# A change to a kernel

A Trainium2 kernel in raw Bass. Each change is traced through the code before it is run; then its result is given, and at the end why.

## The inputs

From the reference program:

~~~python
D_MODEL = 1024
BATCH = 1
SEQ = 256
DEPTH = 2
D_PLE = 256
HEAD_DIM = 64
FOX_WIDTH = D_MODEL // 2
FOX_HEADS = FOX_WIDTH // HEAD_DIM
HGRN_WIDTH = D_MODEL // 2
HGRN_HEADS = HGRN_WIDTH // HEAD_DIM
HGRN_KEY_DIM = HEAD_DIM
HGRN_VAL_DIM = HEAD_DIM
D_MIX = FOX_WIDTH + HGRN_WIDTH
IN_SPLIT_SIZES = (FOX_WIDTH, FOX_WIDTH, FOX_WIDTH, FOX_HEADS, HGRN_WIDTH, HGRN_WIDTH, HGRN_WIDTH, HGRN_WIDTH)
D_IN = sum(IN_SPLIT_SIZES)
IN_SPLIT_IDX = tuple(int(v) for v in np.cumsum(IN_SPLIT_SIZES)[:-1])
Q_BLOCK = 128
CHUNK = 64
D_FF = 2816
N_EXPERTS = 8
TOP_K = 2
D_EXPERT = 3584
N_DENSE = (DEPTH + 1) // 2
N_MOE = DEPTH // 2
EPS = 1e-6
kernel_name = "hybrid_fox_hgrn2_moe_ple_trunk"
_drawn_inputs = setup_inputs
def setup_inputs(seed: int = 0) -> dict:
    key = jax.random.key(seed)
    ks = jax.random.split(key, 21)
    def nrm(k, shape, scale):
        return jax.random.normal(k, shape, jnp.float32) * scale
    def gain(k, shape):
        return 1.0 + nrm(k, shape, 0.02)
    return {
        'x': nrm(ks[0], (BATCH, SEQ, D_MODEL), 1.0),
        'p': nrm(ks[1], (DEPTH, BATCH, SEQ, D_PLE), 1.0),
        'w_in': nrm(ks[2], (DEPTH, D_MODEL, D_IN), D_MODEL ** -0.5),
        'fox_gate_bias': 2.0 + nrm(ks[3], (DEPTH, FOX_HEADS), 0.5),
        'fox_out_gain': gain(ks[4], (DEPTH, FOX_WIDTH)),
        'hgrn_lb_logits': nrm(ks[5], (DEPTH, HGRN_WIDTH), 0.1),
        'hgrn_out_gain': gain(ks[6], (DEPTH, HGRN_WIDTH)),
        'w_out': nrm(ks[7], (DEPTH, D_MIX, D_MODEL), D_MIX ** -0.5),
        'mix_norm_gain': gain(ks[8], (DEPTH, D_MODEL)),
        'ffn_norm_gain': gain(ks[9], (DEPTH, D_MODEL)),
        'ple_norm_gain': gain(ks[10], (DEPTH, D_MODEL)),
        'w_ffn_gate': nrm(ks[11], (N_DENSE, D_MODEL, D_FF), D_MODEL ** -0.5),
        'w_ffn_up': nrm(ks[12], (N_DENSE, D_MODEL, D_FF), D_MODEL ** -0.5),
        'w_ffn_down': nrm(ks[13], (N_DENSE, D_FF, D_MODEL), D_FF ** -0.5),
        'w_router': nrm(ks[14], (N_MOE, D_MODEL, N_EXPERTS), D_MODEL ** -0.5),
        'w_exp_gate': nrm(ks[15], (N_MOE, N_EXPERTS, D_MODEL, D_EXPERT), D_MODEL ** -0.5),
        'w_exp_up': nrm(ks[16], (N_MOE, N_EXPERTS, D_MODEL, D_EXPERT), D_MODEL ** -0.5),
        'w_exp_down': nrm(ks[17], (N_MOE, N_EXPERTS, D_EXPERT, D_MODEL), D_EXPERT ** -0.5),
        'w_ple': nrm(ks[18], (DEPTH, D_PLE, D_MODEL), D_PLE ** -0.5),
        'w_ple_gate': nrm(ks[19], (DEPTH, D_MODEL, D_MODEL), D_MODEL ** -0.5),
        'final_norm_gain': gain(ks[20], (D_MODEL,)),
    }
def setup_inputs(seed=0):
    import zlib
    import numpy as np
    out = dict(_drawn_inputs(seed))
    spreads = {}
    factors = {'hgrn_out_gain': 4.846,
     'ple_norm_gain': 40.115,
     'final_norm_gain': 25.621,
     'ffn_norm_gain': 2.877,
     'fox_out_gain': 2.723}
    for name, (base, spread) in spreads.items():
        noise = np.random.default_rng([zlib.crc32(name.encode()), seed]).standard_normal(out[name].shape)
        drawn = base * np.exp(spread * noise) if base else spread * noise
        out[name] = __import__('jax').numpy.asarray(drawn.astype(out[name].dtype))
    for name, factor in factors.items():
        out[name] = (out[name] * factor).astype(out[name].dtype)
    return out
~~~

## The kernel

This version passes the check below. Parts that the changes do not touch are left out, as marked.

~~~python
from contextlib import ExitStack
import concourse.bass as bass
from concourse import mybir
P = 128
DEPTH = 2
SEQ = 256
TT = SEQ // P
D = 1024
KT = D // P
DPLE = 256
PKT = DPLE // P
HD = 64
NH = 8
W = NH * HD
NP = NH // 2
DIN = 7 * W + NH
DFF = 2816
NE = 8
DEX = 3584
NC = 512
HALF = KT // 2
CHUNK = HALF * NC
RAW = 7
# ... lines 24 to 28 left out
FIELDS = 7
ITEMS = NE + OVER
# ... lines 31 to 46 left out
ROW_NORM = lambda k: (k % 3) * DEPTH * KT + (k // 3) * KT
# ... lines 48 to 82 left out
TURN_NORM = [0, 2, 3, 4, 6, 7]
TURN_MIX = [1, 5]
MOE_NORM = 4
# ... lines 86 to 93 left out
def trunk(nc, x, p, w_in, fox_gate_bias, fox_out_gain, hgrn_lb_logits, hgrn_out_gain, w_out,
# ... lines 95 to 97 left out
    with ctx:
        def sb(name, shape, dt=F32):
            return ctx.enter_context(nc.sbuf_tensor(name, shape, dt))
        def sem(name):
            return ctx.enter_context(nc.semaphore(name))
        def sems(name, n):
            return [sem(f"{name}{i}") for i in range(n)]
        raw_at = (nc.sbuf_base + 31) // 32 * 32
        raw = sb("raw", [P, RAW, CHUNK])
# ... lines 107 to 109 left out
        un = sb("un", [P, TT, D])
        uTh = sb("uTh", [P, KT, SEQ], F32R)
        uTl = sb("uTl", [P, KT, SEQ], F32R)
        hTr_at = (nc.sbuf_base + 31) // 32 * 32
        hTr = sb("hTr", [P, 2, TT * NC], F32R)
# ... lines 115 to 118 left out
        vec = sb("vec", [P, P])
        rows = sb("rows", [P, P])
        ident = sb("ident", [P, P])
        masks = sb("masks", [P, NL, P])
        causal = sb("causal", [P, P])
        before = sb("before", [P, P])
# ... lines 125 to 129 left out
        bias = sb("bias", [P, DEPTH])
        wr = sb("wr", [P, KT, NE])
        iota = sb("iota", [P, P])
# ... lines 133 to 136 left out
        negc = sb("negc", [P, SEQ])
        fgt_at = (nc.sbuf_base + 31) // 32 * 32
        fgt = sb("fgt", [P, 2, SEQ])
        negr = nc.alloc_sbuf_tensor_at("negr", [P, 2, SEQ], F32R, offset=fgt_at)
        eps = sb("eps", [P, 1])
        small_fg = [fgt[:, i, :] for i in range(2)]
# ... lines 143 to 171 left out
        uT = region(10240, KT, SEQ)
# ... lines 173 to 175 left out
        def rounded(name, at, *shape):
            return nc.alloc_sbuf_tensor_at(name, [P, *shape], F32R, offset=work_at + 4 * at)
# ... lines 178 to 184 left out
        sel = region(2048, TT, P)
        xg = region(4096, D)
# ... lines 187 to 192 stand in the diff
        exhT = [[hTr[:, i, r * NC:(r + 1) * NC].rearrange("p (c n) -> p c n", c=4) for i in range(2)] for r in range(2)]
        fgain = region(9216, D)
        fout = region(1024, TT, D)
        psum = [ctx.enter_context(nc.psum_tensor(f"bank{i}", [P, NC], F32)) for i in range(8)]
        def bank(b, *shape):
            if len(shape) == 2:
                return psum[b][:, 0:shape[0] * shape[1]].rearrange("p (a b) -> p a b", a=shape[0])
            return psum[b][:, :]
        at = [0]
        tok = nc.dram_tensor("tok", [SEQ, D], F32).ap()
# ... lines 203 to 207 left out
        ssq, ms, ry, rt = stat(TT), stat(TT), stat(TT), stat(TT)
# ... lines 209 to 214 left out
        logit, top, topf = stat(2 * NE), stat(2 * NE), stat(2 * NE)
# ... lines 216 to 218 left out
        gdiff, gexp, g1, g2 = stat(TT), stat(TT), stat(TT), stat(TT)
        table = stat(FIELDS * NE).rearrange("p (a b) -> p a b", a=FIELDS)
        tprod = small[:, heads_at:heads_at + FIELDS * NE].rearrange("p (a b) -> p a b", a=FIELDS)
        items = stat(FIELDS * (ITEMS + 1)).rearrange("p (a b) -> p a b", a=FIELDS)
        over, nover, hot = stat(NE), stat(NE), stat(NE)
        iitem = stat(6)
# ... lines 225 to 231 left out
        lo_ready = sem("lo_ready")
        gainrow_in = sem("gainrow_in")
        tok_in, xg_in, scattered = sem("tok_in"), sem("xg_in"), sem("scattered")
        pool_turn = sem("pool_turn")
        yb_in = sems("yb_in", TT)
# ... lines 237 to 239 left out
        x_in = sems("x_in", TT)
# ... lines 241 to 243 left out
        wfg_in = sems("wfg_in", DEPTH)
        p_in = sems("p_in", DEPTH)
# ... lines 246 to 250 left out
        rows_known = sem("rows_known")
# ... lines 252 to 254 left out
        dchain = sem("dchain")
# ... lines 256 to 259 left out
        un_ready = sem("un_ready")
        uT_psum = sem("uT_psum")
        tmp_ready = sem("tmp_ready")
        uh_ready = sem("uh_ready")
        uT_ready = sem("uT_ready")
        first_out = sems("first_out", DEPTH)
        first_down = sem("first_down")
# ... lines 267 to 281 stand in the diff
        probs_ready = sems("probs_ready", DEPTH)
        pT_psum = sems("pT_psum", DEPTH)
        pT_ready = sems("pT_ready", DEPTH)
        hgrn_o = sems("hgrn_o", DEPTH)
        fox_o = sems("fox_o", DEPTH)
        hsq, hms, hln, hry = (sems(n, DEPTH) for n in ("hsq", "hms", "hln", "hry"))
        mix_ready = sems("mix_ready", DEPTH)
        ffsil, ffh_ready, ffT_ps, ffT_hi, ffT_ready = (sem(n) for n in ("ffsil", "ffh_ready", "ffT_ps", "ffT_hi", "ffT_ready"))
# ... lines 290 to 295 stand in the diff
        y_ready, hacc, mchain = (sem(n) for n in ("y_ready", "hacc", "mchain"))
        out_ready = sem("out_ready")
        part_sq, part_ms, last_gate = sem("part_sq"), sem("part_ms"), sem("last_gate")
        def rows_of(w2, k0, nk, c0, n):
            return w2[k0 * P:(k0 + nk) * P, c0:c0 + n].rearrange("(k p) n -> p k n", p=P)
# ... lines 301 to 452 left out
        def _(act):
# ... lines 454 to 466 left out
            def norm(k, t):
                nc.scalar.activation(un[:, t, :], h[:, t, :], ACT.Square, accum_out=ssq[:, t:t + 1]).then_inc(sq_done, 1)
                act.wait_ge(sq_done, k * TT + t + 1)
                nc.scalar.activation(ry[:, t:t + 1], ssq[:, t:t + 1], ACT.Sqrt, bias=eps[:, :], scale=1.0 / D).then_inc(ry_ready, 1)
# ... lines 471 to 479 left out
            def hi(n, i):
                s = NSTATIC + n
                act.wait_ge(*exp_filled(n, i))
                act.wait_ge(consumed, i * EXP_LOADS + (s - SPLIT + 1))
                nc.scalar.activation(whi[:, s % SPLIT, :], raw[:, s % RAW, :], ACT.Copy).then_inc(hi_a, 1)
# ... lines 485 to 489 left out
            def unit_exp(l, u):
# ... lines 491 to 495 left out
                for i, hd in enumerate(heads):
                    c = t * NH + hd
                    nc.scalar.activation(probs[u % 2][:, i * n:(i + 1) * n], bank(SBANK[u])[:, i * n:(i + 1) * n], ACT.Exp,
                                         bias=nmax[:, c:c + 1], accum_out=rsum[:, c:c + 1]).then_inc(probs_ready[l], 1)
            def pT_out(l, u):
                act.wait_ge(pT_psum[l], u + 1)
                nc.scalar.activation(probsT[u], bank(SBANK[u], 4, P), ACT.Copy).then_inc(pT_ready[l], 1)
# ... lines 503 to 505 left out
            def head_root(l, j):
                c = slice(j * NH, (j + 1) * NH)
                act.wait_ge(hms[l], j + 1)
                nc.scalar.activation(hy[:, c], hm[:, c], ACT.Ln).then_inc(hln[l], 1)
                act.wait_ge(hln[l], j + 1)
                nc.scalar.activation(hy[:, c], hy[:, c], ACT.Exp, scale=-0.5).then_inc(hry[l], 1)
            def head_hi(l, j):
                half, t = 1 - j // 2, j % 2
                act.wait_ge(tmp_ready, 4 * TURN_MIX[l] + j + 1)
                s = (slice(None), slice(4 * half, 4 * half + 4), slice(t * P, (t + 1) * P))
                nc.scalar.activation(uTh[s], uT[s], ACT.Copy).then_inc(uh_ready, 1)
            def mixer(l):
# ... lines 518 to 533 left out
                nc.scalar.preload_act_table_set("natural_log_exp_and_others")
                if l == 0:
# ... lines 536 to 550 stand in the diff
                        out_of(to[:, 2 * c:2 * c + 2, :], bank(u % 4, 2, SEQ), ACT.Copy, scale, consumed, first + u)
                        hi_upto(first + u + (4 if j == 0 and c == 0 else 5))
                for par in range(2):
                    act.wait_ge(lev[l], 2 * (STEPS - 1) + par + 1)
                    nc.scalar.activation(cross[:, par::2, :], bank(step_bank(STEPS - 1) + par, NP, P), ACT.Copy).then_inc(cross_ready[l], 1)
# ... lines 556 to 580 left out
                if l == 1:
                    act.dma_start(gainrow, ffn_norm_gain[1].rearrange("(a d) -> a d", a=1).to_broadcast([P, D])).then_inc(gainrow_in, 16)
# ... lines 583 to 595 left out
            def p_hi(l):
                act.wait_ge(pT_ps[l], 1)
                nc.scalar.activation(pT[0][:, :, :], bank(P_BANK[l], PKT, SEQ), ACT.Copy).then_inc(pT_hi[l], 1)
# ... lines 599 to 659 left out
            act.wait_ge(h_ready[2], 4)
# ... lines 661 to 668 left out
            act.wait_ge(h_ready[3], 2)
# ... lines 670 to 676 left out
            act.wait_ge(h_ready[3], 4)
# ... lines 678 to 680 left out
            def tokens_hi(i, q):
                act.wait_ge(xT_ps, i * 2 + (q + 1))
                nc.scalar.activation(uTeh[:, 4 * q:4 * q + 4, :], bank(TOKENS[q], 4, P), ACT.Copy).then_inc(euh_ready, 1)
            def last_hi(t):
                for q in range(2):
                    act.wait_ge(uT_psum, 4 * TURN_NORM[5] + 2 * t + q + 1)
                    s = slice(t * P, (t + 1) * P)
                    nc.scalar.activation(uTh[:, 4 * q:4 * q + 4, s], bank(4 + 2 * t + q, 4, P), ACT.Copy).then_inc(uh_ready, 1)
            def y_out(i):
                act.wait_ge(consumed, i * EXP_LOADS + (NSTATIC + EXP_LOADS))
# ... lines 691 to 717 stand in the diff
            def item(i, ahead):
                for n, (kind, r, hf) in enumerate(EXP_ORDER):
# ... lines 720 to 772 left out
        def _(dve):
            V = nc.vector
            chain = [0]
            def link(ins):
                chain[0] += 1
                ins.then_inc(dchain, 1)
                dve.wait_ge(dchain, chain[0])
# ... lines 780 to 785 left out
            def lo_part(n):
                return V.tensor_tensor(wlo[:, n % RAW, :], raw[:, n % RAW, :], whi[:, n % SPLIT, :].bitcast(F32),
                                       ALU.subtract).then_inc(lo_ready, 1)
# ... lines 789 to 793 left out
            def lo(n, i):
                dve.wait_ge(hi_a, i * EXP_LOADS + (NSTATIC + n + 1))
                lo_part(NSTATIC + n)
            def norm_root(k, t):
                c = slice(t, t + 1)
                dve.wait_ge(sq_done, k * TT + t + 1)
                V.tensor_scalar(ms[:, c], ssq[:, c], 1.0 / D, EPS, ALU.mult, ALU.add).then_inc(dchain, 1)
# ... lines 801 to 805 left out
            def norm(k, t):
                norm_root(k, t)
                normed(t)
            def normed(t):
                V.tensor_scalar(un[:, t, :], h[:, t, :], ry[:, t:t + 1], rt[:, t:t + 1], ALU.mult, ALU.mult).then_inc(un_ready, 1)
            def norm_gained(k, t, rows_in):
                norm_root(k, t)
# ... lines 813 to 822 stand in the diff
            def gained(turn, t, row):
                for q in range(2):
                    dve.wait_ge(uT_psum, 4 * turn + 2 * t + q + 1)
                    g = vec[:, row[q]:row[q] + 4].unsqueeze(2).to_broadcast([P, 4, P])
                    V.tensor_tensor(uT[:, 4 * q:4 * q + 4, t * P:(t + 1) * P], bank(4 + 2 * t + q, 4, P), g,
                                    ALU.mult).then_inc(tmp_ready, 1)
            def gains_rest(turn, t):
                for q in range(2):
                    s = (slice(None), slice(4 * q, 4 * q + 4), slice(t * P, (t + 1) * P))
                    dve.wait_ge(uh_ready, split_before(turn) + 2 * t + q + 1)
                    V.tensor_tensor(uTl[s], uT[s], uTh[s].bitcast(F32), ALU.subtract).then_inc(uT_ready, 1)
            def norm_rows(k):
                return [ROW_NORM(k), ROW_NORM(k) + 4]
            top2 = top.rearrange("p (t e) -> p t e", t=TT)
# ... lines 837 to 842 left out
            def rows_to_put(i):
# ... lines 844 to 848 left out
                V.scalar_tensor_tensor(put_row, row_sb, -2.0, unused, ALU.add, ALU.add).then_inc(put_ready, 1)
# ... lines 850 to 852 left out
            def choose_slots():
                for t in range(TT):
                    V.tensor_scalar(sel[:, t, :], iota[:, :], iitem[:, t:t + 1], None, ALU.is_equal).then_inc(sel_ready, 1)
# ... lines 856 to 862 stand in the diff
                V.tensor_scalar(oh1[:, c], iota[:, 0:NE], topf[:, t * NE:t * NE + 1], None, ALU.is_equal).then_inc(dchain, 1)
                chain[0] += 1
                link(V.tensor_scalar(oh2[:, c], iota[:, 0:NE], topf[:, t * NE + 1:t * NE + 2], None, ALU.is_equal))
            def add_to_h(t, n, of, ready):
                hv_ = h[:, t, n * NC:(n + 1) * NC]
                V.tensor_tensor(hv_, of, hv_, ALU.add).then_inc(ready, 1)
# ... lines 869 to 878 left out
            def mixer(l):
# ... lines 880 to 882 left out
                if l == 1:
                    for m in range(NP):
                        V.tensor_scalar(fT[:, m, :], fT[:, m, :], oml[:, l, m:m + 1], lb[:, l, m:m + 1], ALU.mult, ALU.add).then_inc(dchain, 1)
                        chain[0] += 1
                    for m in range(NP):
# ... lines 888 to 894 stand in the diff
                link(V.tensor_scalar(small_fg[0], bank(2)[:, 0:SEQ], bias[:, l:l + 1], None, ALU.add))
                link(V.tensor_scalar(small_fg[1], small_fg[0], -1.0, None, ALU.mult))
                V.tensor_tensor(small_fg[1], small_fg[1], small_fg[0], ALU.min).then_inc(fg_abs[l], 1)
# ... lines 898 to 901 left out
                lo_upto(first + 6)
# ... lines 903 to 909 stand in the diff
                def unit_max(u):
# ... lines 911 to 914 left out
                    cm = causal[:, :].unsqueeze(1).to_broadcast([P, len(heads), P])
# ... lines 916 to 927 left out
                def take(s):
# ... lines 929 to 931 left out
                    for par in range(2):
# ... lines 933 to 936 left out
                        else:
# ... lines 938 to 942 left out
                            of = bank(b + par)[:, 0:TT * NP * HD].rearrange("p (a b m) -> p a b m", a=TT * NP, m=m)
                            V.copy_predicated(to, mask, of).then_inc(lev_d[l], 1)
                def mean_square(j):
# ... lines 946 to 948 left out
                    if j >= 2:
# ... lines 950 to 952 left out
                        V.tensor_tensor(hm[:, c], hm[:, c], ht[:, c], ALU.add).then_inc(hms[l], 1)
                    else:
                        V.tensor_scalar(hm[:, c], hm[:, c], EPS, None, ALU.add).then_inc(hms[l], 1)
# ... lines 956 to 972 left out
                def head_gained(j):
                    half, t = 1 - j // 2, j % 2
                    row = (ROW_FOX if half == 0 else ROW_HGRN) + l * NP
                    dve.wait_ge(uT_psum, 4 * TURN_MIX[l] + j + 1)
                    g = vec[:, row:row + 4].unsqueeze(2).to_broadcast([P, 4, P])
                    V.tensor_tensor(uT[head_part(j)], bank((FOX_BANK if half == 0 else HGRN_BANK)[t], 4, P), g, ALU.mult).then_inc(tmp_ready, 1)
                def head_rest(j):
                    s = head_part(j)
# ... lines 981 to 988 stand in the diff
                if l == 0:
# ... lines 990 to 1044 left out
            def p_lo(l):
                dve.wait_ge(pT_hi[l], 1)
                V.tensor_tensor(pT[1][:, :, :], bank(P_BANK[l], PKT, SEQ), pT[0][:, :, :].bitcast(F32), ALU.subtract).then_inc(pT_rd[l], 1)
# ... lines 1048 to 1111 left out
            for t in range(TT):
                dve.wait_ge(ffT_hi, 2 * (FFR - 1) + t + 1)
                V.tensor_tensor(lastT[1][:, t, :, :], bank(2 + t, 4, P)[:, 0:2, :], lastT[0][:, t, :, :].bitcast(F32),
                                ALU.subtract).then_inc(ffT_ready, 1)
# ... lines 1116 to 1133 left out
            norm(3, 0)
            gains(TURN_NORM[3], 0, norm_rows(3))
            add_ple(0, 1, 0)
            lo_upto(pe0 + 6)
            add_ple(0, 1, 1)
# ... lines 1139 to 1167 stand in the diff
                chain[0] += 1
            dve.wait_ge(ranks, 1)
            dve.wait_ge(sel_count, 2)
            dve.wait_ge(dchain, chain[0])
# ... lines 1172 to 1181 stand in the diff
            V.tensor_copy(iitem[:, 0:4], table[:, 0:4, 0]).then_inc(first_rows, 1)
            def tokens_lo(i, q):
# ... lines 1184 to 1191 stand in the diff
                link(V.tensor_scalar(g1, gexp, 1.0, None, ALU.add))
                link(V.reciprocal(g1, g1))
                link(V.tensor_tensor(g2, gexp, g1, ALU.mult))
            def gates_of_tile(t):
                c = slice(t * NE, (t + 1) * NE)
                link(V.tensor_scalar(table[:, 4 + t, :], oh1[:, c], g1[:, t:t + 1], None, ALU.mult))
# ... lines 1198 to 1203 left out
            def table_piece(n):
# ... lines 1205 to 1214 left out
                elif n == OVER_AT + OVER:
                    link(V.tensor_scalar(items[:, 0:2, NE:ITEMS], items[:, 0:2, NE:ITEMS], -float(P), None, ALU.add))
                    V.tensor_copy(item_expert[:, 0:ITEMS], items[:, FIELDS - 1, 0:ITEMS]).then_inc(table_ready, 1)
            def select(i):
                V.tensor_scalar(iitem.unsqueeze(2), items[:, 0:6, bass.ds(i, 1)], 1.0, None, ALU.mult).then_inc(mchain, 1)
# ... lines 1220 to 1293 left out
            V.scalar_tensor_tensor(fout[:, 0, :], h[:, 0, :], ry[:, 0:1], fgain, ALU.mult, ALU.mult).then_inc(out_ready, 1)
            def gained_out(c0, n):
                V.tensor_tensor(fout[:, 1, c0:c0 + n], h[:, 1, c0:c0 + n], fgain[:, c0:c0 + n], ALU.mult).then_inc(dchain, 1)
                chain[0] += 1
            add_ple(1, 1, 0)
            dve.wait_ge(h_ready[6], 3)
            gained_out(0, NC)
            for j, (c0, n) in enumerate(LAST_PARTS):
# ... lines 1302 to 1304 left out
                V.tensor_tensor(h[:, 1, s], h[:, 1, s], prod[:, 1, s], ALU.add).then_inc(h_ready[6], 1)
                if j == 0:
                    dve.wait_ge(part_sq, 2)
                    link(V.tensor_tensor(ms_part, ssq_part[:, 0:1], ssq_part[:, 1:2], ALU.add))
                    V.tensor_scalar(ms_part, ms_part, 1.0 / D, EPS, ALU.mult, ALU.add).then_inc(part_ms, 1)
                dve.wait_ge(h_ready[6], 4 + j)
# ... lines 1311 to 1318 left out
            for c0 in (0, NC):
                v = fout[:, 1, c0:c0 + NC]
                V.tensor_scalar(v, v, ry[:, 1:2], rt[:, 1:2], ALU.mult, ALU.mult).then_inc(out_ready, 1)
        @block.tensor
        def _(pe):
            T = nc.tensor
# ... lines 1325 to 1334 stand in the diff
                T.matmul(o, sth, mvl, start=False, stop=False)
                return T.matmul(o, stl, mvh, start=False, stop=stop)
# ... lines 1337 to 1353 left out
            def mixer(l):
                unit = [0]
                def begin():
# ... lines 1357 to 1359 left out
                    elif u == 6:
                        pe.wait_ge(fg_abs[l], 1)
# ... lines 1362 to 1376 left out
                def quarter(name, b, t, hf):
# ... lines 1378 to 1380 left out
                    elif hf == 1:
                        last.then_inc(tile0_in[l], 1)
                def forget(c0, n):
                    pe.wait_ge(wfg_in[l], 32)
# ... lines 1385 to 1391 stand in the diff
                        pe.wait_ge(proj_a[l], 6)
                        if l == 1:
                            pe.wait_ge(key_ready, 1)
                    elif s >= 2:
# ... lines 1396 to 1418 left out
                def pair_logits(i):
                    if i == 0:
                        pe.wait_ge(consts, CONSTS)
                        pe.wait_ge(negc_ready[l], 1)
                        pe.wait_ge(proj_a[l], 10)
# ... lines 1424 to 1430 stand in the diff
                    t, _, some = UNITS[u0]
# ... lines 1432 to 1591 left out
                out_part(0, 0, 0)
                head_turn(3)
# ... lines 1594 to 1600 stand in the diff
                for t in range(TT):
                    for k in range(PKT):
                        last = T.transpose(bank(P_BANK[l], PKT, SEQ)[:, k, t * P:(t + 1) * P], pn[:, t, k * P:(k + 1) * P], ident[:, :])
                last.then_inc(pT_ps[l], 1)
# ... lines 1605 to 1614 left out
            def gated(l, chunk_in, turn_next):
# ... lines 1616 to 1624 left out
                for n, hf in QUARTERS[:2] if l == 1 else QUARTERS:
                    one_tile(bank(6 + n), chunk_in(1 + 2 * n + hf), 1, hf, HALF).then_inc(consumed, 1)
# ... lines 1627 to 1630 left out
            T.transpose(bank(0)[:, 0:GAINS], rows[0:GAINS, :], ident[0:GAINS, 0:GAINS]).then_inc(vec_T, 1)
# ... lines 1632 to 1703 left out
            pe.wait_ge(pT_rd[0], 1)
            for t in range(TT):
                embed(0, arrived(PLE0[0]), t)
            gated(0, lambda k: arrived(PLE0[k]), lambda: norm(3, 0))
# ... lines 1708 to 1741 stand in the diff
                for q in range(2):
                    for c in range(4):
# ... lines 1744 to 1763 stand in the diff
                    return parts(NSTATIC + n, k)
                def turn(r):
                    pe.wait_ge(exh_ready, i * EXR + (r + 1))
# ... lines 1767 to 1775 stand in the diff
                        if r == 0 and hf == 0:
                            pe.wait_ge(y_ready, i * 2 + 2)
# ... lines 1778 to 1784 left out
                    else:
                        if hf == 0 and r >= 2:
                            pe.wait_ge(exh_ready, i * EXR + (r - 1))
                        wh, wl = chunk_in(n, HALF)
                        for k in range(HALF):
                            kk = hf * HALF + k
                            last = product(bank((0 if kind == "g" else 2) + r % 2), uTeh[:, kk, :], uTel[:, kk, :],
                                           wh[:, k, :], wl[:, k, :], start=kk == 0, stop=kk == KT - 1)
                    last.then_inc(consumed, 1)
# ... lines 1794 to 1800 stand in the diff
                        turn(EXR - 1)
            def tail_in(k):
                pe.wait_ge(lo_ready, n_items * EXP_LOADS + (NSTATIC + k + 1))
                return parts(NSTATIC + k, PKT if k == 0 else HALF)
            pe.wait_ge(euh_ready, n_items * 2 + 2)
            pe.wait_ge(eul_ready, n_items * 2 + 2)
            pe.wait_ge(slot_ready, TT)
            for t in range(TT):
                for q in range(2):
# ... lines 1810 to 1815 stand in the diff
            gated(1, tail_in, lambda: None)
            pe.wait_ge(ple_sig[1], 1)
            for j, (c0, n) in enumerate(LAST_PARTS):
# ... lines 1819 to 1828 left out
SBANK = [4, 5, 6, 7, 4, 5]
FOX_BANK = [6, 7]
# ... lines 1831 to 1837 stand in the diff
LAST_UP = EXP_ORDER.index(("u", EXR - 1, 1))
SELECT_AT = LAST_UP - 12
TOKENS = [7, 3]
# ... lines 1841 to 1867 left out
~~~

## The check

Each version is built for the chip and then run in the instruction-level simulator with its race detector on. The run must end, and the outputs must be finite and agree with the reference within bounds. A version can fail by a data race, a semaphore race, a deadlock, NaN or inf, wrong values, a read of memory that it has not written, or a refusal by the build. The simulator fills memory that was never written with NaN and refuses most reads of bytes that still belong to an earlier tile.

## Change 1, to the kernel above

~~~diff
--- before.py
+++ after.py
@@ -187,6 +187,8 @@
         ysb = region(5120, D)
         back = [region(6144, 2, D), region(10240, 2, D)]
         slot_of = region(2304, TT, P)
+        first_sel = rounded("first_sel", 2304, TT, P)
+        half_rows = [[hTr[:, i, :].rearrange("p (k n) -> p k n", k=KT), v[:, :, P:2 * P]] for i, v in enumerate((uTh, uTl))]
         zrow = region(8192, D)
         gainrow = region(8192, D)
         uTeh, uTel = uTh[:, :, 0:P], uTl[:, :, 0:P]
@@ -267,15 +269,16 @@
         first_gate = sems("first_gate", DEPTH)
         h_ready = {k: sem(f"h_ready{k}") for k in (1, 2, 3, 4, 6)}
         lb_max, lb_exp, lb_ready = sem("lb_max"), sem("lb_exp"), sem("lb_ready")
-        fgp = sems("fgp", DEPTH)
+        fgp = sem("fgp")
         proj_a = sems("proj_a", DEPTH)
         tile0_in = sems("tile0_in", DEPTH)
         key_ready = sem("key_ready")
-        fg_abs, fg_exp, fg_ln, negc_ready = (sems(n, DEPTH) for n in ("fg_abs", "fg_exp", "fg_ln", "negc_ready"))
+        fg_abs, negc_ready = (sems(n, DEPTH) for n in ("fg_abs", "negc_ready"))
+        fg_exp, fg_ln = sem("fg_exp"), sem("fg_ln")
         x_ready = sems("x_ready", DEPTH)
         lev = sems("lev", DEPTH)
         lev_d = sems("lev_d", DEPTH)
-        negh_ready, negl_ready = sems("negh_ready", DEPTH), sems("negl_ready", DEPTH)
+        negh_ready, negl_ready = sem("negh_ready"), sem("negl_ready")
         cross_ready = sems("cross_ready", DEPTH)
         logits = sems("logits", DEPTH)
         nmax_ready = sems("nmax_ready", DEPTH)
@@ -290,6 +293,7 @@
         pT_ps, pT_hi, pT_rd, ple_sig = (sems(n, DEPTH) for n in ("ppT_psum", "ppT_hi", "ppT_ready", "ple_sig"))
         rlog, rdiff, rexp, sel_count, ranks, table_ready = (sem(n) for n in ("rlog", "rdiff", "rexp", "sel_count", "ranks", "table_ready"))
         count_ready, first_rows = sem("count_ready"), sem("first_rows")
+        turned_q0, rows_hi, rows_lo, low_ps = (sem(n) for n in ("turned_q0", "rows_hi", "rows_lo", "low_ps"))
         sel_ready, row_ps, get_ready, put_ready, xT_ps, euh_ready, eul_ready = (sem(n) for n in (
             "sel_ready", "row_ps", "get_ready", "put_ready", "xT_ps", "euh_ready", "eul_ready"))
         exsil, exh_ready, exT_ps, exT_hi, exT_ready = (sem(n) for n in ("exsil", "exh_ready", "exT_ps", "exT_hi", "exT_ready"))
@@ -536,15 +540,15 @@
                     act.wait_ge(lb_max, 1)
                     nc.scalar.activation(lbb, lba, ACT.Exp).then_inc(lb_exp, 1)
                 act.wait_ge(fg_abs[l], 1)
-                nc.scalar.activation(small_fg[1], small_fg[1], ACT.Exp).then_inc(fg_exp[l], 1)
-                act.wait_ge(fg_exp[l], 1)
-                nc.scalar.activation(small_fg[1], small_fg[1], ACT.Ln, bias=1.0).then_inc(fg_ln[l], 1)
+                nc.scalar.activation(small_fg[1], small_fg[1], ACT.Exp).then_inc(fg_exp, 1)
+                act.wait_ge(fg_exp, l + 1)
+                nc.scalar.activation(small_fg[1], small_fg[1], ACT.Ln, bias=1.0).then_inc(fg_ln, 1)
                 hi_upto(first + 8)
                 if l == 0:
                     act.wait_ge(consts, CONSTS)
                     nc.scalar.activation(pickr[:, :, :], pick[:, :, :], ACT.Copy)
                 act.wait_ge(negc_ready[l], 1)
-                nc.scalar.activation(negr[:, 0, :], negc[:, :], ACT.Copy).then_inc(negh_ready[l], 1)
+                nc.scalar.activation(negr[:, 0, :], negc[:, :], ACT.Copy).then_inc(negh_ready, 1)
                 for j, (to, scale) in enumerate(((hqT, 1.0), (qT, HD ** -0.5), (kT, 1.0))):
                     for c in range(2):
                         u = 5 + 2 * j + c
@@ -691,27 +695,34 @@
                 act.wait_ge(scattered, i * 16 + 16)
                 for q in range(2):
                     nc.scalar.activation(ysb[:, q * NC:(q + 1) * NC], bank(5 + q), ACT.Copy).then_inc(y_ready, 1)
+            def hi_rows(t):
+                nc.scalar.activation(half_rows[0][t], un[:, t, :].rearrange("p (k n) -> p k n", k=KT), ACT.Copy).then_inc(rows_hi, 1)
             nc.scalar.preload_act_table(ACT.Sqrt)
             load_p(1)
-            for t in range(TT):
-                act.wait_ge(h_ready[4], 2 * t + 2)
-                norm(MOE_NORM, t)
-                if t == 1:
-                    p_hi(1)
-                hi(2 + t, 0)
-                act.wait_ge(un_ready, MOE_NORM * TT + t + 1)
-                if t == 0:
-                    act.dma_start(tok[0:P, :], un[:, 0, :]).then_inc(tok_in, 16)
+            act.wait_ge(h_ready[4], 2)
+            norm(MOE_NORM, 0)
+            act.wait_ge(un_ready, MOE_NORM * TT + 1)
+            act.dma_start(tok[0:P, :], un[:, 0, :]).then_inc(tok_in, 16)
+            hi_rows(0)
+            hi(2, 0)
+            act.wait_ge(h_ready[4], 4)
+            norm(MOE_NORM, 1)
+            act.wait_ge(uT_psum, 4 * TURN_NORM[MOE_NORM] + 3)
+            nc.scalar.activation(uT[:, 0:4, P:2 * P], bank(6, 4, P), ACT.Copy).then_inc(turned_q0, 1)
+            hi(3, 0)
+            act.wait_ge(un_ready, MOE_NORM * TT + 2)
+            hi_rows(1)
             nc.scalar.preload_act_table(ACT.Exp)
             act.dma_start(gainrow, ple_norm_gain[1].rearrange("(a d) -> a d", a=1).to_broadcast([P, D])).then_inc(gainrow_in, 16)
             act.dma_start(fgain, final_norm_gain.rearrange("(a d) -> a d", a=1).to_broadcast([P, D])).then_inc(fgain_in, 16)
             act.wait_ge(rdiff, 1)
             nc.scalar.activation(gexp, gdiff, ACT.Exp).then_inc(rexp, 1)
+            for q in range(2):
+                tokens_hi(0, q)
+            p_hi(1)
             act.wait_ge(scattered, 16)
             for q in range(2):
                 nc.scalar.activation(ysb[:, q * NC:(q + 1) * NC], ident[:, :].unsqueeze(1).to_broadcast([P, 4, P]), ACT.Copy).then_inc(y_ready, 1)
-            for q in range(2):
-                tokens_hi(0, q)
             act.wait_ge(count_ready, 2)
             n_items = act.value_load(item_expert[0:1, ITEMS:ITEMS + 1], min_val=NE, max_val=ITEMS)
             last_item = act.value_load(item_expert[0:1, ITEMS + 1:ITEMS + 2], min_val=NE - 1, max_val=ITEMS - 1)
@@ -813,10 +824,13 @@
                 link(V.tensor_tensor(ry[:, t:t + 1], ry[:, t:t + 1], rt[:, t:t + 1], ALU.mult))
                 dve.wait_ge(gainrow_in, 16 * rows_in)
                 V.scalar_tensor_tensor(un[:, t, :], h[:, t, :], ry[:, t:t + 1], gainrow, ALU.mult, ALU.mult).then_inc(un_ready, 1)
-            def ungained_turn(t):
-                for q in range(2):
-                    dve.wait_ge(uT_psum, 4 * TURN_NORM[MOE_NORM] + 2 * t + q + 1)
-                    V.tensor_copy(uT[:, 4 * q:4 * q + 4, t * P:(t + 1) * P], bank(4 + 2 * t + q, 4, P)).then_inc(tmp_ready, 1)
+            def raw_turn(t, q):
+                dve.wait_ge(uT_psum, 4 * TURN_NORM[MOE_NORM] + 2 * t + q + 1)
+                V.tensor_copy(uT[:, 4 * q:4 * q + 4, t * P:(t + 1) * P], bank(4 + 2 * t + q, 4, P)).then_inc(tmp_ready, 1)
+            def lo_rows(t, k0, k1):
+                dve.wait_ge(rows_hi, t + 1)
+                V.tensor_tensor(half_rows[1][t][:, k0:k1, :], un[:, t, k0 * P:k1 * P].rearrange("p (k n) -> p k n", n=P),
+                                half_rows[0][t][:, k0:k1, :].bitcast(F32), ALU.subtract).then_inc(rows_lo, 1)
             def gains(turn, t, row):
                 gained(turn, t, row)
                 gains_rest(turn, t)
@@ -856,7 +870,7 @@
             def choose(t):
                 c = slice(t * NE, (t + 1) * NE)
                 dve.wait_ge(rlog, t + 1)
-                link(V.tensor_copy(logit[:, c], bank(0)[:, c]))
+                link(V.tensor_copy(logit[:, c], bank(t)[:, 0:NE]))
                 link(V.max(top[:, c], logit[:, c]))
                 link(V.max_index(topi[:, c], top[:, c], logit[:, c]))
                 link(V.tensor_copy(topf[:, c], topi[:, c]))
@@ -888,7 +902,7 @@
                         V.tensor_scalar(keyT[:, m, :], keyT[:, m, :], oml[:, l, m:m + 1], None, ALU.mult).then_inc(
                             key_ready if m == NP - 1 else dchain, 1)
                         chain[0] += 0 if m == NP - 1 else 1
-                dve.wait_ge(fgp[l], 1)
+                dve.wait_ge(fgp, l + 1)
                 if l == 0:
                     dve.wait_ge(small_in, 48)
                     dve.wait_ge(zeroed, ZEROED)
@@ -903,7 +917,7 @@
                 for m in LEVELS[:-1]:
                     pair = spans[m].rearrange("p (b u) -> p b u", u=2)
                     link(V.tensor_tensor(spans[2 * m], pair[:, :, 0], pair[:, :, 1], ALU.mult))
-                dve.wait_ge(fg_ln[l], 1)
+                dve.wait_ge(fg_ln, l + 1)
                 link(V.scalar_tensor_tensor(small_fg[0], small_fg[0], 0.0, small_fg[1], ALU.min, ALU.subtract))
                 link(V.tensor_tensor_scan(small_fg[1], ones[:, :], small_fg[0], 0.0, ALU.mult, ALU.add))
                 V.tensor_scalar(negc[:, :], small_fg[1], -1.0, None, ALU.mult).then_inc(negc_ready[l], 1)
@@ -981,8 +995,8 @@
                     dve.wait_ge(uh_ready, split_before(TURN_MIX[l]) + j + 1)
                     V.tensor_tensor(uTl[s], uT[s], uTh[s].bitcast(F32), ALU.subtract).then_inc(uT_ready, 1)
                 lo_upto(first + 9)
-                dve.wait_ge(negh_ready[l], 1)
-                V.tensor_tensor(negr[:, 1, :], negc[:, :], negr[:, 0, :].bitcast(F32), ALU.subtract).then_inc(negl_ready[l], 1)
+                dve.wait_ge(negh_ready, l + 1)
+                V.tensor_tensor(negr[:, 1, :], negc[:, :], negr[:, 0, :].bitcast(F32), ALU.subtract).then_inc(negl_ready, 1)
                 dve.wait_ge(proj_a[l], 6)
                 V.tensor_tensor(qP, hqT, fT, ALU.mult).then_inc(x_ready[l], 1)
                 dve.wait_ge(x_ready[l], 1)
@@ -1139,29 +1153,33 @@
             norm(3, 1)
             gains(TURN_NORM[3], 1, norm_rows(3))
             mixer(1)
+            dve.wait_ge(rows_known, TT + 1)
+            router_gain = vec[:, ROW_NORM(MOE_NORM):ROW_NORM(MOE_NORM) + KT].unsqueeze(2).to_broadcast([P, KT, NE])
+            V.tensor_tensor(wr[:, :, :], wr[:, :, :], router_gain, ALU.mult).then_inc(dchain, 1)
+            V.tensor_copy(table[:, FIELDS - 1, :], iota[:, 0:NE]).then_inc(dchain, 1)
+            V.memset(iitem, 0.0).then_inc(dchain, 1)
+            V.memset(items, -1.0).then_inc(dchain, 1)
+            chain[0] += 4
+            dve.wait_ge(dchain, chain[0])
             for n in range(2):
                 dve.wait_ge(first_out[1], n + 1)
                 add_to_h(0, n, bank(2 * n), h_ready[4])
             norm_gained(MOE_NORM, 0, 1)
-            lo(2, 0)
-            ungained_turn(0)
+            raw_turn(0, 0)
+            raw_turn(0, 1)
+            lo_rows(0, 0, KT)
             dve.wait_ge(consumed, done(("out", 1, 0, 0)))
             add_to_h(1, 0, bank(1), h_ready[4])
             dve.wait_ge(consumed, done(("out", 1, 1, 0)))
             add_to_h(1, 1, bank(3), h_ready[4])
-            norm_gained(MOE_NORM, 1, 1)
             choose(0)
             V.tensor_tensor(selected[:, 0:NE], oh1[:, 0:NE], oh2[:, 0:NE], ALU.add).then_inc(sel_count, 1)
-            ungained_turn(1)
-            p_lo(1)
-            dve.wait_ge(rows_known, TT + 1)
-            V.tensor_copy(table[:, FIELDS - 1, :], iota[:, 0:NE]).then_inc(dchain, 1)
-            V.memset(iitem, 0.0).then_inc(dchain, 1)
-            V.memset(items, -1.0).then_inc(dchain, 1)
-            chain[0] += 3
+            raw_turn(1, 1)
+            norm_gained(MOE_NORM, 1, 1)
             choose(1)
             V.tensor_tensor(selected[:, NE:2 * NE], oh1[:, NE:2 * NE], oh2[:, NE:2 * NE], ALU.add).then_inc(sel_count, 1)
-            V.tensor_tensor(gdiff, top2[:, :, 1], top2[:, :, 0], ALU.subtract).then_inc(rdiff, 1)
+            link(V.tensor_tensor(gdiff, top2[:, :, 1], top2[:, :, 0], ALU.subtract))
+            V.tensor_tensor(gdiff, gdiff, ry, ALU.mult).then_inc(rdiff, 1)
             for t in range(TT):
                 c = slice(t * NE, (t + 1) * NE)
                 V.tensor_scalar(table[:, 2 + t, :], oh2[:, c], row_of[:, t:t + 1], None, ALU.add).then_inc(dchain, 1)
@@ -1172,10 +1190,13 @@
             ranked = table[:, 0:TT, :]
             link(V.scalar_tensor_tensor(ranked, bank(RANKS)[:, 0:TT * NE].rearrange("p (t e) -> p t e", t=TT), 1.0,
                                         selected.rearrange("p (t e) -> p t e", t=TT), ALU.add, ALU.mult))
+            for t in range(TT):
+                V.tensor_scalar(first_sel[:, t, 0:P], iota[:, 0:P], 1.0, table[:, t, 0:1], ALU.add, ALU.is_equal).then_inc(sel_ready, 1)
+            lo_rows(1, 0, HALF)
+            dve.wait_ge(sel_ready, TT)
             link(V.tensor_scalar(ranked, ranked, -1.0, None, ALU.add))
-            for t in range(TT):
-                V.tensor_scalar(sel[:, t, :], iota[:, :], table[:, t, 0:1], None, ALU.is_equal).then_inc(sel_ready, 1)
-            link(V.tensor_scalar(over, bank(RANKS)[:, 2 * NE:3 * NE], float(P), None, ALU.is_gt))
+            dve.wait_ge(ranks, 2)
+            link(V.tensor_scalar(over, bank(COUNTS)[:, 0:NE], float(P), None, ALU.is_gt))
             link(V.tensor_tensor_scan(nover, ones[:, 0:NE], over, 0.0, ALU.mult, ALU.add))
             for k in range(2):
                 V.tensor_scalar(item_expert[:, ITEMS + k:ITEMS + k + 1], nover[:, NE - 1:NE], float(NE - k), None, ALU.add).then_inc(count_ready, 1)
@@ -1184,8 +1205,12 @@
                 dve.wait_ge(euh_ready, i * 2 + (q + 1))
                 V.tensor_tensor(uTel[:, 4 * q:4 * q + 4, :], bank(TOKENS[q], 4, P), uTeh[:, 4 * q:4 * q + 4, :].bitcast(F32),
                                 ALU.subtract).then_inc(eul_ready, 1)
+            lo_rows(1, HALF, KT)
             for q in range(2):
-                tokens_lo(0, q)
+                dve.wait_ge(low_ps, q + 1)
+                V.tensor_copy(uTel[:, 4 * q:4 * q + 4, :], bank(FIRST_LOW[q], 4, P)).then_inc(eul_ready, 1)
+            lo(2, 0)
+            p_lo(1)
             lo(3, 0)
             def gates_known():
                 dve.wait_ge(rexp, 1)
@@ -1325,10 +1350,13 @@
             def norm(k, t):
                 pe.wait_ge(un_ready, k * TT + t + 1)
                 transposes(t)
-            def transposes(t):
+            def raw(t):
+                pe.wait_ge(h_ready[4], 2 * t + 2)
+                transposes(t, h)
+            def transposes(t, of=un):
                 for q in range(2):
                     for c in range(4):
-                        last = T.transpose(bank(4 + 2 * t + q, 4, P)[:, c, :], un[:, t, (4 * q + c) * P:(4 * q + c + 1) * P], ident[:, :])
+                        last = T.transpose(bank(4 + 2 * t + q, 4, P)[:, c, :], of[:, t, (4 * q + c) * P:(4 * q + c + 1) * P], ident[:, :])
                     last.then_inc(uT_psum, 1)
             def product(o, sth, stl, mvh, mvl, start, stop):
                 T.matmul(o, sth, mvh, start=start, stop=False)
@@ -1385,7 +1413,7 @@
                     for k in range(KT):
                         last = T.matmul(bank(2)[:, c0:c0 + n], wfg[:, k, :], uT[:, k, c0:c0 + n], start=k == 0, stop=k == KT - 1)
                     if c0 + n == SEQ:
-                        last.then_inc(fgp[l], 1)
+                        last.then_inc(fgp, 1)
                 def step(s):
                     b0 = step_bank(s)
                     if s == 0:
@@ -1424,7 +1452,7 @@
                         pe.wait_ge(lev_d[l], 2 * (STEPS - 1))
                     if i == 1:
                         pe.wait_ge(cross_ready[l], 2)
-                        pe.wait_ge(negl_ready[l], 1)
+                        pe.wait_ge(negl_ready, l + 1)
                     if i == 2:
                         pe.wait_ge(pT_ready[l], 2)
                     u0 = 2 * i
@@ -1594,7 +1622,10 @@
                 out_part(1, 0, 0)
                 out_part(0, 1, 1)
                 out_part(0, 0, 1)
-                norm(3 * l + 1, 0)
+                if l == 0:
+                    norm(1, 0)
+                else:
+                    raw(0)
                 out_part(1, 0, 1)
             def turn_p(l):
                 pe.wait_ge(p_in[l], 16)
@@ -1708,34 +1739,36 @@
             mixer(1)
             def warm(n):
                 for _ in range(n):
-                    T.transpose(bank(1)[:, 0:P], ident[:, :], ident[:, :])
+                    T.transpose(bank(2)[:, 0:P], ident[:, :], ident[:, :])
             pe.wait_ge(small_in, 48)
-            turn_p(1)
             def scores_of(t):
-                pe.wait_ge(tmp_ready, 4 * TURN_NORM[MOE_NORM] + 2 * t + 2)
                 for k in range(KT):
-                    last = T.matmul(bank(0)[:, t * NE:(t + 1) * NE], uT[:, k, t * P:(t + 1) * P], wr[:, k, :], start=k == 0, stop=k == KT - 1)
+                    if t == 1 and k == 0:
+                        pe.wait_ge(turned_q0, 1)
+                    elif t == 0 and k == 0:
+                        pe.wait_ge(tmp_ready, 4 * TURN_NORM[MOE_NORM] + 2)
+                    elif t == 1 and k == HALF:
+                        pe.wait_ge(tmp_ready, 4 * TURN_NORM[MOE_NORM] + 3)
+                    last = T.matmul(bank(t)[:, 0:NE], uT[:, k, t * P:(t + 1) * P], wr[:, k, :], start=k == 0, stop=k == KT - 1)
                 last.then_inc(rlog, 1)
             scores_of(0)
-            pe.wait_ge(h_ready[4], 4)
-            warm(14)
-            norm(MOE_NORM, 1)
+            raw(1)
+            warm(4)
+            scores_of(1)
             one = ones[:, 0:P]
             s0, s1 = selected[:, 0:NE], selected[:, NE:2 * NE]
-            warm(4)
-            scores_of(1)
             pe.wait_ge(sel_count, 1)
             T.matmul(bank(RANKS)[:, 0:NE], before[:, :], s0, start=True, stop=True)
-            warm(10)
+            T.matmul(bank(RANKS)[:, NE:2 * NE], one, s0, start=True, stop=False)
+            T.matmul(bank(COUNTS)[:, 0:NE], one, s0, start=True, stop=False)
+            turn_p(1)
             pe.wait_ge(sel_count, 2)
-            T.matmul(bank(RANKS)[:, NE:2 * NE], before[:, :], s1, start=True, stop=False)
-            T.matmul(bank(RANKS)[:, NE:2 * NE], one, s0, start=False, stop=True)
-            T.matmul(bank(RANKS)[:, 2 * NE:3 * NE], one, s0, start=True, stop=False)
-            T.matmul(bank(RANKS)[:, 2 * NE:3 * NE], one, s1, start=False, stop=True).then_inc(ranks, 1)
-            def rows_of_item(i, b):
+            T.matmul(bank(RANKS)[:, NE:2 * NE], before[:, :], s1, start=False, stop=True).then_inc(ranks, 1)
+            T.matmul(bank(COUNTS)[:, 0:NE], one, s1, start=False, stop=True).then_inc(ranks, 1)
+            def rows_of_item(i, b, s):
                 pe.wait_ge(sel_ready, i * 2 + 2)
                 for t in range(TT):
-                    last = T.matmul(bank(b)[:, 0:2], sel[:, t, :], iitem[:, 2 + t:5 + t:2], start=t == 0, stop=t == TT - 1)
+                    last = T.matmul(bank(b)[:, 0:2], s[:, t, :], iitem[:, 2 + t:5 + t:2], start=t == 0, stop=t == TT - 1)
                 last.then_inc(row_ps, 1)
             def turn_tokens(i):
                 pe.wait_ge(xg_in, i * 16)
@@ -1744,20 +1777,23 @@
                         k = 4 * q + c
                         last = T.transpose(bank(TOKENS[q], 4, P)[:, c, :], xg[:, k * P:(k + 1) * P], ident[:, :])
                     last.then_inc(xT_ps, 1)
-            warm(8)
+            def first_tokens(part, q, banks, done_):
+                for c in range(4):
+                    for t in range(TT):
+                        last = T.matmul(bank(banks[q], 4, P)[:, c, :], half_rows[part][t][:, 4 * q + c, :], first_sel[:, t, :], start=t == 0, stop=t == TT - 1)
+                last.then_inc(done_, 1)
             pe.wait_ge(sel_ready, 2)
-            for q in range(2):
-                for c in range(4):
-                    k = 4 * q + c
-                    for t in range(TT):
-                        last = T.matmul(bank(TOKENS[q], 4, P)[:, c, :], un[:, t, k * P:(k + 1) * P], sel[:, t, :], start=t == 0, stop=t == TT - 1)
-                last.then_inc(xT_ps, 1)
-            pe.wait_ge(first_rows, 1)
-            rows_of_item(0, RANKS_ROW)
-            pe.wait_ge(pT_rd[1], 1)
-            warm(8)
+            pe.wait_ge(rows_hi, 2)
+            first_tokens(0, 0, TOKENS, xT_ps)
+            first_tokens(0, 1, TOKENS, xT_ps)
+            pe.wait_ge(rows_lo, 2)
+            first_tokens(1, 0, FIRST_LOW, low_ps)
             pe.wait_ge(count_ready, 2)
             n_items = pe.value_load(item_expert[0:1, ITEMS:ITEMS + 1], min_val=NE, max_val=ITEMS)
+            pe.wait_ge(rows_lo, 3)
+            first_tokens(1, 1, FIRST_LOW, low_ps)
+            pe.wait_ge(first_rows, 1)
+            rows_of_item(0, RANKS_ROW, first_sel.bitcast(F32))
             with pe.Fori(0, n_items) as i:
                 def chunk_in(n, k):
                     pe.wait_ge(lo_ready, i * EXP_LOADS + (NSTATIC + n + 1))
@@ -1767,9 +1803,10 @@
                     for c in range(4):
                         last = T.transpose(bank(4, 4, P)[:, c, :], exh[r % 2][:, c * P:(c + 1) * P], ident[:, :])
                     last.then_inc(exT_ps, 1)
-                pe.wait_ge(euh_ready, i * 2 + 2)
-                pe.wait_ge(eul_ready, i * 2 + 2)
                 for n, (kind, r, hf) in enumerate(EXP_ORDER):
+                    if n < 2:
+                        pe.wait_ge(euh_ready, i * 2 + (n + 1))
+                        pe.wait_ge(eul_ready, i * 2 + (n + 1))
                     if kind == "d":
                         if hf == 0:
                             pe.wait_ge(exT_ready, i * EXR + (r + 1))
@@ -1794,7 +1831,7 @@
                     if kind == "g" and hf == 0 and r >= 1:
                         turn(r - 1)
                     if n == SELECT_AT + 1:
-                        rows_of_item(i + 1, 7)
+                        rows_of_item(i + 1, 7, sel)
                     if n == LAST_UP:
                         turn_tokens(i + 1)
                     if n == LAST_UP + 1:
@@ -1810,6 +1847,7 @@
                     if t == 0:
                         pe.wait_ge(y_ready, n_items * 2 + (1 + q))
                     T.matmul(bank(LAST_BANK[t][q]), slot_of[:, t, :], ysb[:, q * NC:(q + 1) * NC], start=True, stop=True).then_inc(last_y, 1)
+            pe.wait_ge(pT_rd[1], 1)
             embed(1, tail_in(0), 0)
             norm(5, 0)
             embed(1, tail_in(0), 1)
@@ -1831,7 +1869,9 @@
 HGRN_BANK = [3, 0]
 P_BANK = [0, 2]
 RANKS = 5
-RANKS_ROW = 6
+RANKS_ROW = 5
+COUNTS = 4
+FIRST_LOW = [6, 1]
 PUT_AT = 6
 GATES_AT = 9
 OVER_AT = 14
~~~

### Trace

1. Hunks in order.
 - Views: `first_sel` (F32R, work offset 2304), `half_rows` over `hTr` and tile 1 of `uTh`/`uTl`.
 - Semaphores: `fgp`, `fg_exp`, `fg_ln`, `negh_ready`, `negl_ready` become single; new `turned_q0`, `rows_hi`, `rows_lo`, `low_ps`.
 - ACT mixer: waits become `l + 1`.
 - ACT tail: `hi_rows`, a copy of bank 6 into `uT`, `tokens_hi` and `p_hi(1)` reordered.
 - DVE: `raw_turn`, `lo_rows`; `choose` reads `bank(t)`; `wr` multiplied by the gain; `gdiff` times `ry`; selection written to `first_sel`; `over` from `COUNTS`; `tokens_lo(0)` replaced by copies from `FIRST_LOW`; `lo(2, 0)` and `p_lo(1)` moved.
 - PE: `raw`, `scores_of`, split counts, `first_tokens`, `rows_of_item(…, s)`, waits for `n < 2` inside the loop, `pT_rd[1]` wait moved behind the loop.
 - Constants: `RANKS_ROW = 5`, `COUNTS = 4`, `FIRST_LOW = [6, 1]`.

2. Merged semaphores. `fgp` gets one increment per mixer and DVE waits `l + 1`: 1, then 2. `fg_exp`, `fg_ln`, `negh_ready`, `negl_ready` follow the same count. Could the l=1 increment meet the l=0 wait? The l=1 `Exp` comes after ACT's own l=0 wait for `fg_exp`; the l=1 `Ln` follows `fg_abs[1]`, which DVE raises after its l=0 wait for `fg_ln`; `negc_ready[1]` covers `negh_ready` on ACT. For `negl_ready`, the l=1 increment on DVE lies behind PE's l=1 forget matmuls (`fgp` 2), after PE's l=0 wait. These close.

3. New buffers. `first_sel` takes 2304 to 2560, the range of `slot_of`, while `sel` is 2048 to 2304. DVE writes both tiles of it after `link(... ranked ...)`; PE reads after `sel_ready` 2. Its last read, `rows_of_item(0, RANKS_ROW, first_sel.bitcast(F32))`, precedes the loop. A write of `slot_of` is in left-out lines, and its order is not visible; `slot_ready` serves the tail.
 `half_rows[0] = [hTr[:,0], uTh[:,:,128:256]]` and `half_rows[1] = [hTr[:,1], uTl[:,:,128:256]]`. `hi_rows(0)` and `hi_rows(1)` write the high parts; `lo_rows(0, 0, KT)`, `lo_rows(1, 0, HALF)`, `lo_rows(1, HALF, KT)` write the low parts, giving `rows_lo` 1, 2, 3. PE waits `rows_hi` 2, `rows_lo` 2 for k 0..3, then 3 for k 4..7. All bytes are written before they are read. The mixer's reads of `uTh` tile 1 ended before `consumed` for `("out", 1, 1, 0)`, which DVE awaits before `norm_gained(MOE_NORM, 1, 1)`; `un_ready` carries that to ACT.

4. Router values. `transposes(t, h)` gives raw h, `wr` carries the gain, and the missing positive row factor leaves top 2 unchanged; `gdiff` times `ry` restores it. `ry` for both tiles is written before by `norm_gained` with `link`. In `scores_of(1)`, k 0..3 need the ACT copy (`turned_q0` 1) and k 4..7 need `tmp_ready` base plus 3. DVE increments: `raw_turn(0,0)`, `(0,1)`, `(1,1)` give 1, 2, 3. The waits match. The `wr` product is waited for through `dchain` before `raw_turn`, so it is covered for PE as well.

5. Banks before the loop. Bank 0: scores after `h_ready[4]` 2, behind DVE's read. Bank 1: scores of tile 1 after `raw(1)`'s `h_ready[4]` 4, behind `add_to_h(1, 0, bank(1))`. Banks 4 and 5: the counts follow `tmp_ready` base plus 2, so the raw turn reads are over. Bank 5: `one, s0` starts columns 8:16 and `before, s1` accumulates with `start=False`. The Trainium skill's page on PSUM says a first matmul clears a whole bank's bits; no other start falls in bank 5 or 4 between the two halves, as `turn_p(1)` writes bank 2. Bank 6 for `FIRST_LOW[0]` follows `turned_q0`; bank 1 for `FIRST_LOW[1]` follows `rows_lo` 3, later on DVE than `choose(1)`. Bank 5 for the row numbers follows `first_rows`, later than DVE's `ranked` read. Bank 4 in the loop follows `count_ready`, behind `over`. All close.

6. Expert inputs. DVE copies `FIRST_LOW` after `low_ps` 1 and 2 and raises `eul_ready`. PE waits `euh_ready` and `eul_ready` at n=0 for value 1 and n=1 for value 2. ACT raises `euh_ready` in `tokens_hi(0, q)`. Later trips keep `i * 2 + (n + 1)`. Since n=0 and 1 carry halves 0 and 1, this holds.

7. The moved wait. `pe.wait_ge(pT_rd[1], 1)` stood before `pe.Fori`; now it stands before `embed(1, tail_in(0), 0)`, behind the loop. Which reads did it protect? `P_BANK = [0, 2]`, so `turn_p(1)` puts the transposed p in bank 2. ACT's `p_hi(1)` reads `bank(P_BANK[l], PKT, SEQ)`, and DVE's `p_lo(1)` reads bank 2 after `pT_hi[1]`. In the loop, `product(bank((0 if kind == "g" else 2) + r % 2), ...)` writes bank 2 for ("u", 0, 0).

8. Where does ("u", 0, 0) stand in `EXP_ORDER`? The list is left out. `turn(r - 1)` after ("g", 1, 0) waits for `exh_ready` 1, which needs both halves of u 0. So both halves come no later than that point, and half 0 first, as `start=kk == 0`. With g 0 halves, that puts ("u", 0, 0) at n ≤ 2.

9. Does another wait order it? At n=2 PE holds `euh_ready` 2, `eul_ready` 2 and `lo_ready` of NSTATIC + 3.
 DVE order is: copies raising `eul_ready`, `lo(2, 0)`, `p_lo(1)`, `lo(3, 0)`. `lo_part(NSTATIC + 2)` is the increment to NSTATIC + 3, one before `p_lo(1)`. So that wait passes with `p_lo` unstarted. Only n=3, waiting for `lo(3, 0)`, would cover it.
 ACT order is: `tokens_hi(0, 0)`, `tokens_hi(0, 1)`, `p_hi(1)`, then the `y_ready` copies. `euh_ready` 2 comes from just before `p_hi(1)`. The wait `y_ready, i * 2 + 2` applies to kind "d" only, and `exh_ready` in this branch only to r ≥ 2. `count_ready` and `first_rows` are raised earlier on DVE. `chunk_in` shows one wait and no more.

10. So the first u product may write bank 2 while ACT or DVE still reads it. On the unhindered timing the g products probably take longer than `p_hi` and `p_lo`, so values may come out right. No semaphore expresses that order, though. The Trainium skill's page on PSUM says a TensorE write and another engine's read of one bank and quadrant at once are a collision, and engines run independently.

11. Weighing: steps 2 to 6 show no certain fault on values, counts or unwritten bytes. Steps 7 to 9 leave the write of bank 2 by ("u", 0, 0) unordered with the `p_hi(1)` and `p_lo(1)` reads, an ordering that the old place of the `pT_rd[1]` wait supplied. The forecast is that the race detector reports it on bank 2.

Verdict before the run: it fails with a data race (chance of passing: 12 in 100).

### Result

The version failed with a data race.

~~~text
PsumBankConflict: PSUM bank conflict (core 0): PE WRITE(bank2) and the earlier DVE READ(bank2) both use PSUM bank 2, partitions 0-31, and nothing orders them: the earlier instruction is DVE instruction #460 and engine PE is only synchronized with DVE instructions through #459.
Prior Instruction I-3238 : DVE TensorTensor wait:S[ppT_hi1]>=1 out=[dt.float32r@pT1_56_set:[[512, 128], [1, 512]]] in=[dt.float32@bank2_set:[[512, 128], [1, 512]], dt.float32@pT0_55_set:[[512, 128], [1, 512]]] op=AluOpType.subtract  update:S[ppT_ready1]++1
Current Instruction I-7479 :  PE Matmult wait:S[lo_ready]>=R[PE_tmp_7476] out=[dt.float32@bank2_set:[[512, 128], [1, 512]]] in=[dt.float32r@whi_set+8192:[[12288, 128], [1, 512]], dt.float32r@uTh_set:[[2048, 128], [1, 128]]] start_tensor_calc=True stop_tensor_calc=False tile_size=(128, 128) tile_position=(0, 0) 
~~~

## Trying a fix

Steps 7 to 9 found it: DVE #460, the subtract that raises `ppT_ready1`, is `p_lo(1)`; #459 is `lo(2, 0)`. The first u product's `lo_ready` wait stops there. Placing `p_lo(1)` before `lo(2, 0)` puts both bank 2 reads behind that wait and leaves the g products free of it.

~~~diff
--- before.py
+++ after.py
@@ -1210,6 +1210,6 @@
                 dve.wait_ge(low_ps, q + 1)
                 V.tensor_copy(uTel[:, 4 * q:4 * q + 4, :], bank(FIRST_LOW[q], 4, P)).then_inc(eul_ready, 1)
+            p_lo(1)
             lo(2, 0)
-            p_lo(1)
             lo(3, 0)
             def gates_known():
~~~

The `lo_ready` increment for n=2 now follows `p_lo(1)` on DVE, and `p_lo(1)` itself waits for `pT_hi[1]`, so ACT's read is covered too. No count changes. `p_hi(1)` needs only `pT_ps[1]` and the token copies before it, none of which needs `lo(2, 0)`, so no cycle arises. The remaining risk is a later fault in the loop or tail, such as `slot_of` over `first_sel`, that this one hid. Chance of passing: 77 in 100.

The patched version passed the check.

The run confirms that `lo(2, 0)` behind `p_lo(1)` orders bank 2; the patched version was not run on a chip. The patch cures the fault and keeps the `pT_rd[1]` wait behind the loop, but `lo(2, 0)` can no longer start before `pT_hi[1]`. That the u product stands at n=2 is inferred. "needs only `pT_ps[1]` and the token copies" is false: ACT also passes `act.wait_ge(rdiff, 1)`, raised earlier on DVE. No second place shows.

## Why change 1 failed

Before the change, `pe.wait_ge(pT_rd[1], 1)` ahead of `pe.Fori` protected these reads.

The deciding rule is in the message: a TensorE write and an earlier VectorE read use one PSUM bank and quadrant, and nothing orders them; the Trainium skill's PSUM page adds that the two at once collide, raising an error, and that the read can return wrong data. A chip is exposed whenever the two overlap. Nothing rules that out, because `p_lo(1)` follows the very increment that the matmul waits for. Whether they overlap on a chip was not run.

The trace in hindsight. The forecast was right, by the right cause. Steps 7 to 9 decided it. The message does not name what #459 is, but `lo(2, 0)` stands directly before `p_lo(1)`, and the patched version, which swaps just these two, passed.

Step 8's "n ≤ 2" and step 6's "n=0 and 1 carry halves 0 and 1" rest on the left-out `EXP_ORDER`; the message and the passing swap fit n=2. Step 10's "g products probably take longer" is an unsupported guess about timing. The ACT read in `p_hi(1)` was also called unordered; the message names only DVE, so that pair is likely but not shown. Step 3 left the write of `slot_of` open on left-out lines; the patched version, which keeps these buffers, shows only that the simulator finds no race there.

To carry over. When a wait is moved past a loop, list each later write to the PSUM bank it guarded, and count which instruction on the reading engine the remaining waits really prove. A semaphore raised just before the guarded read does not cover it.
